# A change to a kernel

A Trainium2 kernel in Tile. Each change is traced through the code before it is run; then its result is given, and at the end why.

## The inputs

From the reference program:

~~~python
D_MODEL = 1024
BATCH = 1
SEQ = 512
DEPTH = 1
EPS = 1e-5
SSD_EXPAND = 2
D_SSD = SSD_EXPAND * D_MODEL
SSD_HEAD_DIM = 64
SSD_HEADS = D_SSD // SSD_HEAD_DIM
SSD_GROUPS = 4
SSD_STATE = 128
SSD_CONV = 4
SSD_CHUNK = 128
D_CONV_IN = D_SSD + 2 * SSD_GROUPS * SSD_STATE
POOL_WINDOWS = (2, 4, 8, 16)
N_POOL_GROUPS = len(POOL_WINDOWS)
D_POOL = D_MODEL
POOL_GROUP_DIM = D_POOL // N_POOL_GROUPS
N_BRANCHES = 2
IN_SPLITS = (D_SSD, D_CONV_IN, SSD_HEADS, D_POOL, N_BRANCHES * D_MODEL)
D_IN_PROJ = sum(IN_SPLITS)
N_EXPERTS = 32
TOP_K = 4
D_EXPERT = D_MODEL
SWIGLU_LIMIT = 7.0
SWIGLU_ALPHA = 1.702
MOE_BLOCK = 128
kernel_name = 'hybrid_ssd_pool_moe_adaln_block'
_first_inputs = setup_inputs
~~~

The reference program's inputs, by name, type and shape:

~~~text
x: float32 [1, 512, 1024]
c: float32 [1, 1024]
w_ada: float32 [1, 1024, 6144]
b_ada: float32 [1, 6144]
norm_mix_w: float32 [1, 1024]
w_in: float32 [1, 1024, 8224]
conv_w: float32 [1, 4, 3072]
conv_b: float32 [1, 3072]
dt_bias: float32 [1, 32]
a_log: float32 [1, 32]
d_skip: float32 [1, 32]
ssd_norm_w: float32 [1, 2048]
w_ssd_out: float32 [1, 2048, 1024]
w_pool: float32 [1, 4, 256, 256]
pool_scale: float32 [1, 1024]
w_pool_out: float32 [1, 1024, 1024]
w_out: float32 [1, 1024, 1024]
norm_ffn_w: float32 [1, 1024]
w_router: float32 [1, 1024, 32]
b_router: float32 [1, 32]
w_gu: float32 [1, 32, 1024, 2048]
b_gu: float32 [1, 32, 2048]
w_down: float32 [1, 32, 1024, 1024]
b_down: float32 [1, 32, 1024]
norm_final_w: float32 [1024]
~~~

## The kernel

This version passes the check below. Parts that the changes do not touch are left out, as marked.

~~~python
from contextlib import ExitStack
import numpy as np
import concourse.bass as bass
import concourse.tile as tile
from concourse import mybir
from concourse._compat import with_exitstack
F32 = mybir.dt.float32
F32R = mybir.dt.float32r
BF16 = mybir.dt.bfloat16
I32 = mybir.dt.int32
U32 = mybir.dt.uint32
AF = mybir.ActivationFunctionType
ALU = mybir.AluOpType
AX = mybir.AxisListType
PSUM = bass.MemoryType.PSUM
DRAM = bass.MemoryType.DRAM
P = 128
D = 1024
T = 512
NB = 4
KD = 8
NH = 32
NE = 32
EPS = 1e-5
# ... lines 25 to 34 stand in the diff
R_N = 128
FIXED, SMALL = 2, 15
# ... lines 37 to 45 stand in the diff
                 probe=None):
    nc = tc.nc
    V, S, G, TE, SP = nc.vector, nc.scalar, nc.gpsimd, nc.tensor, nc.sync
    sb = ctx.enter_context(tc.tile_pool(name="sb", bufs=1))
    pm = ctx.enter_context(tc.tile_pool(name="pm", bufs=4, space=PSUM))
    dr = ctx.enter_context(tc.tile_pool(name="dr", bufs=1, space=DRAM))
    uid = [0]
    def T_(tag, cols_, dt=F32, parts=P):
        uid[0] += 1
        return sb.tile([parts, cols_], dt, tag=tag, name=f"{tag}_{uid[0]}")
    def bank(tag="mm"):
        uid[0] += 1
        return pm.tile([P, 512], F32, tag=tag, name=f"{tag}_{uid[0]}")
    class Halves:
        def __init__(self, tag):
            self.t, self.i = T_(tag, 1024), -1
# ... lines 62 to 65 left out
    class Rot:
        def __init__(self, tags):
            self.tags, self.i = tags, -1
        def __call__(self, cols_=512, dt=F32, parts=P):
            self.i += 1
            return T_(self.tags[self.i % len(self.tags)], cols_, dt, parts)
    def stt(out_, in0, s, in1, op0, op1):
        V.scalar_tensor_tensor(out_, in0, s, in1, op0, op1)
    def tt(out_, in0, in1, op):
        V.tensor_tensor(out_, in0, in1, op=op)
    def split(hi, lo, src):
        S.activation(hi, src, AF.Copy)
        V.tensor_tensor(lo, src, hi.bitcast(F32), op=ALU.subtract)
    cs = T_("cst", C_N)
# ... lines 80 to 86 left out
    ident = cs[:, C_ID:C_ID + P]
    tri = cs[:, C_TRI:C_TRI + P]
    ones = cs[:, C_ONE:C_ONE + P]
    iota = cs[:, C_IOTA:C_IOTA + P]
    iota1 = cs[:, C_IOTA + 1:C_IOTA + 1 + P]
# ... lines 92 to 95 left out
    eps1 = T_("eps1", 1)
# ... lines 97 to 100 left out
    def load(src, tag=None, n=2048):
# ... lines 102 to 105 left out
    def load_split(src, m=2048):
        r = load(src, n=m)
        hi, lo = wh_rot(m, F32R), wl_rot(m, F32R)
# ... lines 109 to 129 left out
    b12 = T_("b12", 512, F32R, parts=64)
# ... lines 131 to 134 left out
    y_d = dr.tile([T + P, D], F32, name="y_d")
    def ada_pe(ws):
        ps = bank("mm")
        for hf in range(2):
            w = ws[hf]
            for k in range(4):
                kk = hf * 4 + k
# ... lines 142 to 145 left out
    def ada_dve(ws):
        acc = acc_rot()
        for hf in range(2):
            w = ws[hf]
            for k in range(4):
                kk = hf * 4 + k
# ... lines 152 to 156 left out
        ps = bank("mm")
        TE.matmul(ps, ones, acc, start=True, stop=False)
# ... lines 159 to 169 left out
        TE.matmul(ssq, ones, sq, start=k == 0, stop=k == KD - 1)
    rstd = T_("q6", 512)
    S.activation(rstd, ssq, AF.Sqrt, bias=eps1, scale=1.0 / D)
# ... lines 173 to 178 left out
        ps = ada_dve(ada_w[j])[0] if j % 2 else ada_pe(ada_w[j])
# ... lines 180 to 191 left out
    def hl(k):
        return hlT[k // 4][:, (k % 4) * 512:(k % 4 + 1) * 512]
    for k in range(KD):
# ... lines 195 to 198 left out
        split(hh(k), hl(k), xk(k))
    def proj(ps, wh, wl):
        for k in range(KD):
            a, b = wh[:, k * P:(k + 1) * P], wl[:, k * P:(k + 1) * P]
            TE.matmul(ps, a, hh(k), start=k == 0, stop=False)
            TE.matmul(ps, a, hl(k), start=False, stop=False)
            TE.matmul(ps, b, hh(k), start=False, stop=k == KD - 1)
    def proj2(pss, wh, wl):
        for k in range(KD):
            for i, ps in enumerate(pss):
                c0 = i * 1024 + k * P
                a, b = wh[:, c0:c0 + P], wl[:, c0:c0 + P]
                TE.matmul(ps, a, hh(k), start=k == 0, stop=False)
                TE.matmul(ps, a, hl(k), start=False, stop=False)
                TE.matmul(ps, b, hh(k), start=False, stop=k == KD - 1)
    i32c = iota[:, 0:NE]
    wrt = T_("wrt", 256)
    GV = T_("GV", NB * NE * 3, BF16)
    GVv = GV.rearrange("p (b e c) -> p b e c", b=NB, e=NE)
    tokc = T_("tokc", 2 + 2 * NB, BF16)
    V.memset(tokc, 0.0)
    V.tensor_copy(tokc[:, 0:1], cs[:, C_P:C_P + 1])
    V.memset(tokc[:, 1:2], 1.0)
    V.tensor_copy(tokc[:, 2:2 + 2 * NB].rearrange("p (b c) -> p b c", c=2)[:, :, 0], cs[:, C_B:C_B + NB])
    bt = T_("bt", 1536, F32R)
# ... lines 224 to 232 stand in the diff
            SP.dma_start(br[r * 32:(r + 1) * 32, :], ball[:, (r // 2) * 1536:(r // 2 + 1) * 1536])
        S.activation(bt, br, AF.Copy)
        for r in (32, 96):
            V.tensor_tensor(bt[r:r + 32, :], br[r:r + 32, :], bt[r:r + 32, :].bitcast(F32), op=ALU.subtract)
    def v3(ap):
        return ap.rearrange("p (c h) -> p c h", c=NB)
    def rowb(o):
        return rw[:, o:o + NH].unsqueeze(1).to_broadcast([P, NB, NH])
    dt, negA, a2 = T_("dt", P), T_("negA", NH), T_("a2", 2 * P)
    ac, dte, eac, cdk = T_("ac", P), T_("dte", P), T_("eac", P), T_("cdk", P)
    AH = T_("AH", 512, F32R, parts=64)
    def make_dt():
        whi, wlo = load_split(wdt, 1024)
        ps = bank("mm")
        proj(ps, whi, wlo)
        dfm = T_("q8", 512, parts=NH)
        S.activation(dfm, ps[0:NH, :], AF.Copy)
        pdt = bank("ss")
        for b in range(NB):
            TE.transpose(pdt[:, b * NH:(b + 1) * NH], dfm[:, b * P:(b + 1) * P], ident[0:NH, 0:NH])
        dx, da, dq, dp = T_("q9", P), T_("q10", P), T_("q11", P), T_("q12", P)
# ... lines 254 to 256 left out
        S.activation(da, da, AF.Exp, scale=-1.0)
        V.tensor_scalar(dq, da, 2.0, None, op0=ALU.add)
        V.reciprocal(dq, dq)
# ... lines 260 to 295 left out
    for gi in range(4):
# ... lines 297 to 302 left out
        pss = [bank("mm") for i in range(2)]
# ... lines 304 to 308 left out
        for i in range(2):
# ... lines 310 to 322 left out
            hi, lo = pph(512, F32R), ppl(512, F32R)
# ... lines 324 to 338 left out
    for jj in range(4):
        whi, wlo = load_split(wpo[jj])
        for i in range(2):
# ... lines 342 to 349 left out
            st = st_rot()
# ... lines 351 to 355 left out
        S.activation(acc, ps, AF.Identity, scale=cwh[:, j * 4 + 3:j * 4 + 4], bias=cwh[:, Q_CB + j:Q_CB + j + 1])
# ... lines 357 to 363 left out
    def hb(src, g8, n, c=None):
# ... lines 365 to 390 left out
    def proj_xs(g):
        Xd, y = T_("S4", 2048), T_("S5", 2048)
        for ii in range(2):
            whi, wlo = load_split(wx[g * 3 + 1 + ii])
            for i2 in range(2):
# ... lines 396 to 398 left out
                xs = cv_rot()
# ... lines 400 to 425 left out
    def ssd(g):
# ... lines 427 to 447 left out
        for hp in range(4):
            py = bank("ss")
            py4 = py.rearrange("p (c h q) -> p c h q", c=NB, h=2)
            for h2 in range(2):
# ... lines 452 to 456 left out
                for c in range(NB):
                    S.activation(dec[:, c * P:(c + 1) * P], pseg[:, c * P:(c + 1) * P], AF.Relu, scale=-1.0,
                                 bias=ac[:, c * NH + hg:c * NH + hg + 1])
# ... lines 460 to 470 left out
        S.activation(ss4, ss4, AF.Sqrt, bias=eps4, scale=1.0 / 512.0)
# ... lines 472 to 475 left out
        for i in range(4):
            pt = bank("ss")
# ... lines 478 to 498 left out
    def add_up(g):
        def f(j, ps):
            st = st_rot()
            S.activation(st, ps, AF.Copy)
            if g == 0:
                G.dma_start(ys_d[j], st)
            else:
                G.dma_start(ys_d[j], st, accum_op=ALU.add)
        return f
    gt_rot, yl_rot = Rot(["q4", "q5", "q6", "q7"]), Rot(["q8", "q9", "q10"])
    def gate(whi, wlo, i):
        ps = bank("mm")
        proj(ps, whi[:, i * 1024:(i + 1) * 1024], wlo[:, i * 1024:(i + 1) * 1024])
        t = gt_rot()
        S.activation(t, ps, AF.Tanh, scale=0.5)
        return t
    mod_d = dr.tile([8, 512], F32, name="mod_d")
# ... lines 516 to 518 left out
        ps, acc = ada_dve([load(wada[4 + r, hf]) for hf in range(2)])
# ... lines 520 to 527 left out
    def router_weights():
        pl_ = bank("ss")
# ... lines 530 to 564 left out
    def last(j, ps):
        SP.dma_start(ysum(j), ys_d[j])
        tt(ysum(j), ysum(j), ps, ALU.add)
    ssd_out(3, last)
    gam = [T_("q11", 512), T_("q12", 512)]
    Af = [T_("q13", 512), T_("q14", 512)]
    sht = T_("y", 1024)
    shf = [sht[:, 0:512], sht[:, 512:1024]]
    gaf = [T_("q8", 512), T_("q9", 512)]
    for n in range(2):
        SP.dma_start(gam[n], mod_d[n].partition_broadcast(P))
        SP.dma_start(shf[n], mod_d[2 + n].partition_broadcast(P))
        scf = acc_rot()
        SP.dma_start(scf, mod_d[4 + n].partition_broadcast(P))
        SP.dma_start(Af[n], nfw[n * 512:(n + 1) * 512].partition_broadcast(P))
        stt(Af[n], scf, 1.0, Af[n], ALU.add, ALU.mult)
        SP.dma_start(gaf[n], mod_d[6 + n].partition_broadcast(P))
    mhT = [T_("S7", 2048, F32R), T_("S8", 2048, F32R)]
    mlT = [T_("r3", 2048, F32R), T_("r4", 2048, F32R)]
    for j in range(KD):
        if j % 2 == 0:
            whi, wlo = load_split(wg[j // 2])
        t = gate(whi, wlo, j % 2)
        stt(t, t, 1.0, ysum(j), ALU.add, ALU.mult)
        tt(t, t, mp(j), ALU.add)
        fs = slice((j % 4) * 512, (j % 4 + 1) * 512)
        split(mhT[j // 4][:, fs], mlT[j // 4][:, fs], t)
    x2t = [T_("S0", 2048), T_("S1", 2048)]
# ... lines 593 to 622 stand in the diff
    ss2, r2 = T_("ss2", 2 * NB), T_("r2", NB)
    lg, mx, ix = T_("lg", NB * NE), T_("mx", NB * 8), T_("ix", NB * 8, U32)
    xr_rot, h_rot = Rot(["q10", "q15", "q16"]), Rot(["S2", "S3"])
    plg = bank("ss")
    def make_h(b):
        h = h_rot(1024)
        for m in range(2):
            ns = slice(m * 512, (m + 1) * 512)
# ... lines 631 to 640 stand in the diff
                ks = slice((k % 4) * 512, (k % 4 + 1) * 512)
                a, bb = w2[k // 4][0][:, ks], w2[k // 4][1][:, ks]
                mo = (k % 4) * 512 + b * P
                mh_, ml_ = mhT[k // 4][:, mo:mo + P], mlT[k // 4][:, mo:mo + P]
                TE.matmul(ps, mh_, a, start=k == 0, stop=False)
                TE.matmul(ps, mh_, bb, start=False, stop=False)
                TE.matmul(ps, ml_, a, start=False, stop=k == KD - 1)
            t = gt_rot()
            tt(t, ps, gam[n], ALU.mult)
            xs = x2[b][:, n * 512:(n + 1) * 512]
            tt(xs, xs, t, ALU.add)
            pt = bank("ss")
            for k in range(4):
                TE.transpose(pt[:, k * P:(k + 1) * P], xs[:, k * P:(k + 1) * P], ident)
            xr = xr_rot()
            S.activation(xr, pt, AF.Copy)
            S.activation(t, xs, AF.Square, accum_out=ss2[:, 2 * b + n:2 * b + n + 1])
            be = slice(b * NE, (b + 1) * NE)
            for k in range(4):
                kk = n * 4 + k
                TE.matmul(plg[:, be], xr[:, k * P:(k + 1) * P], wrt[:, kk * NE:(kk + 1) * NE], start=k == 0, stop=k == 3)
# ... lines 662 to 664 left out
            rb = r2[:, b:b + 1]
            tt(rb, ss2[:, 2 * b:2 * b + 1], ss2[:, 2 * b + 1:2 * b + 2], ALU.add)
            S.activation(rb, rb, AF.Sqrt, bias=eps1, scale=1.0 / D)
# ... lines 668 to 687 left out
        V.tensor_reduce(v3(Mb), ohe, axis=AX.X, op=ALU.add)
# ... lines 689 to 703 left out
        V.tensor_reduce(sm, e4v, axis=AX.X, op=ALU.add)
# ... lines 705 to 707 left out
        V.tensor_reduce(v3(gt), ohe, axis=AX.X, op=ALU.add)
# ... lines 709 to 721 left out
        V.tensor_scalar(lt, kr, kc, None, op0=ALU.is_lt)
        V.tensor_reduce(rc, lt, axis=AX.X, op=ALU.add)
        RM = T_("E", NE, F32R)
        V.tensor_scalar(RM, i32c, rc, None, op0=ALU.is_equal)
# ... lines 726 to 729 left out
    def turn_routing():
        w, RM = rk["w"], rk["RM"].bitcast(F32)
        pt = bank("ss")
# ... lines 733 to 741 left out
    def permute():
# ... lines 743 to 746 left out
        pos = T_("posm", P)
# ... lines 748 to 755 left out
    def overflow_table():
# ... lines 757 to 760 left out
        V.tensor_scalar(nbk, ex, 0.0, None, op0=ALU.is_gt)
        for lim in (128.0, 256.0, 384.0):
            V.tensor_scalar(tmp, ex, lim, None, op0=ALU.is_gt)
# ... lines 764 to 768 left out
        stt(dcap, nbk, -128.0, dcap, ALU.mult, ALU.add)
        tt(tmp[:, 0:NE - 1], deid[:, 1:NE], deid[:, 0:NE - 1], ALU.subtract)
        V.memset(tmp[:, NE - 1:NE], 0.0)
        le = T_("q16", 512)
        lev = le.rearrange("p (u e) -> p u e", u=16)
        tt(lev, ce.unsqueeze(1).to_broadcast([P, 16, NE]), iota[:, 0:16].unsqueeze(2).to_broadcast([P, 16, NE]), ALU.is_le)
        ruf, euf, ubase, eui, novi = T_("ruf", 16), T_("euf", 16), T_("ubase", 16), T_("eui", 16, I32), T_("novi", 1, I32)
        V.tensor_reduce(ruf, lev, axis=AX.X, op=ALU.add)
        V.tensor_scalar(ruf, ruf, float(NE - 1), None, op0=ALU.min)
        V.tensor_copy(novi, ce[:, NE - 1:NE])
        lew = T_("q15", 512)
        lwv = lew.rearrange("p (u e) -> p u e", u=16)
        tt(lwv, lev, dcap.unsqueeze(1).to_broadcast([P, 16, NE]), ALU.mult)
        V.tensor_reduce(ubase, lwv, axis=AX.X, op=ALU.add)
        stt(ubase, iota[:, 0:16], 128.0, ubase, ALU.mult, ALU.add)
        V.tensor_scalar(ubase, ubase, float(room(0)), None, op0=ALU.add)
        tt(lwv, lev, tmp.unsqueeze(1).to_broadcast([P, 16, NE]), ALU.mult)
        V.tensor_reduce(euf, lwv, axis=AX.X, op=ALU.add)
        V.tensor_copy(eui, euf)
        return ruf, euf, ubase, eui, novi
# ... lines 789 to 937 stand in the diff
            ("ec", 2, F32), ("ub", 1, F32), ("eo", NE, F32), ("pu", 4, F32), ("gvu", 12, BF16), ("gvf", 12, F32)))
        V.tensor_copy(ec[:, 0:1], tab["euf"][:, u])
        V.tensor_copy(ec[:, 1:2], tab["ruf"][:, u])
        V.tensor_copy(ub, tab["ubase"][:, u])
        V.tensor_scalar(eo, i32c, ec[:, 1:2], None, op0=ALU.is_equal)
        gvt = T_("q16", 512)
        pv = gvt[:, 0:P].rearrange("p (b e) -> p b e", b=NB)
        tt(pv, rk["pos"], eo.unsqueeze(1).to_broadcast([P, NB, NE]), ALU.mult)
        V.tensor_reduce(pu, pv, axis=AX.X, op=ALU.add)
        V.tensor_scalar(pu, pu, ub, None, op0=ALU.subtract)
        gvx = gvt[:, P:P + 384].rearrange("p (b c e) -> p b c e", b=NB, c=3)
        for b in range(NB):
            tt(gvx[:, b], GVv[:, b].rearrange("p e c -> p c e"), eo.unsqueeze(1).to_broadcast([P, 3, NE]), ALU.mult)
        V.tensor_reduce(gvf.rearrange("p (b c) -> p b c", c=3), gvx, axis=AX.X, op=ALU.add)
        V.tensor_copy(gvu, gvf)
        eT = T_("eT", 2, F32R)
        V.tensor_scalar(eT, cs[:, C_PM:C_PM + 2], ec[:, 0:1], None, op0=ALU.is_equal)
        return dict(pos=lambda b: pu[:, b:b + 1], gv=lambda b: gvu[:, b * 3:(b + 1) * 3], sel=eT[:, 0:1], **weights(ev))
    order = order_of_ranks()
    big = order.index(NE - 1)
    tab, wts = {}, {}
    def pos_of(u):
        pv = posv if u < FIXED else rk["pos"]
        return lambda b: pv[:, b, order[u]:order[u] + 1]
    def gv_of(u):
        return lambda b: GVv[:, b, order[u], :]
    def sel_of(u):
        return rk["RM"][:, order[u]:order[u] + 1]
    def weights_of(u):
        if u not in wts:
            wts[u] = weights(order[u] if u < FIXED else
                             SP.value_load(rk["eidi"][0:1, order[u]:order[u] + 1], min_val=0, max_val=NE - 1))
# ... lines 970 to 1077 stand in the diff
        SP.dma_start(fin[n], nfin[n * 512:(n + 1) * 512].partition_broadcast(P))
    o_rot = Rot(["r0", "r1", "r2", "bc0"])
    rf = T_("rf", NB)
    ots = [o_rot(1024) for b in range(NB)]
    for b in range(NB):
        rb = rf[:, b:b + 1]
        S.activation(ots[b], t0[b], AF.Square, accum_out=rb)
        S.activation(rb, rb, AF.Sqrt, bias=eps1, scale=1.0 / D)
        V.reciprocal(rb, rb)
        for n in range(2):
            ns = slice(n * 512, (n + 1) * 512)
            stt(ots[b][:, ns], t0[b][:, ns], rb, fin[n], ALU.mult, ALU.mult)
        SP.dma_start(out[b * P:(b + 1) * P, :], ots[b])
def _consts():
    c = np.zeros((P, C_ALL), np.float32)
    i = np.arange(P)
    c[:, C_ID:C_ID + P] = np.eye(P)
    c[:, C_TRI:C_TRI + P] = i[:, None] <= i[None, :]
    c[:, C_STRI:C_STRI + P] = i[:, None] < i[None, :]
    c[:, C_ONE:C_ONE + P] = 1.0
    c[:, C_IOTA:C_IOTA + P + 1] = np.arange(P + 1)[None, :]
    c[:, C_E:C_E + 32] = (i[:, None] % 32) == np.arange(32)[None, :]
    for g in range(4):
        c[:, C_RC + g * 16:C_RC + (g + 1) * 16] = 1.0 / np.minimum(np.arange(16) + 1, 2 << g)
    c[:, C_P], c[:, C_NP] = i, -i
    c[:, C_P5] = i + 512
    c[:, C_PM:C_PM + 2] = (i % 32)[:, None]
    c[:, C_B:C_B + 4] = np.arange(4) * P - 512
    key = np.arange(NE)
# ... lines 1107 to 1112 stand in the diff
def _layout(i):
    A = np.ascontiguousarray
    def tiles(w):
        return w.reshape(KD, P, w.shape[1] // P, P).transpose(2, 1, 0, 3)
    def pairs(t):
        return t.reshape(-1, 2, P, 1024).transpose(0, 2, 1, 3).reshape(-1, P, 2048)
# ... lines 1119 to 1122 left out
    fcol = lambda v: v.reshape(-1, P).T
    cols = np.concatenate([
        i["conv_w"][0].reshape(4, 24, P).transpose(2, 1, 0).reshape(P, 96), fcol(i["conv_b"][0]),
        fcol(i["ssd_norm_w"][0]), fcol(i["pool_scale"][0]), fcol(i["norm_mix_w"][0]), fcol(i["c"][0]),
        fcol(i["norm_ffn_w"][0])], axis=1)
    rows = np.concatenate([i["a_log"][0], i["dt_bias"][0], i["d_skip"][0], i["b_router"][0]])
    order = [t for g in range(4) for t in (16 + g, 20 + g, 4 * g, 4 * g + 1, 4 * g + 2, 4 * g + 3)]
    d = dict(
        cst=_consts(), cols=A(cols), rows=rows,
        xt=A(x), xf=A(x.T.reshape(2, 4, P, T).transpose(0, 2, 1, 3).reshape(2, P, 2048)),
        wada=A(halves(i["w_ada"][0])), bada=A(i["b_ada"][0].reshape(12, 512)),
        wx=A(pairs(tiles(w_in[:, 2048:5120])[order])),
        wz=A(halves(w_in[:, 0:2048]).reshape(8, P, 2048)),
        wdt=A(np.pad(w_in[:, 5120:5152].reshape(KD, P, NH).transpose(1, 0, 2), ((0, 0), (0, 0), (0, P - NH))).reshape(P, 1024)),
        wu=A(pairs(tiles(w_in[:, 5152:6176]))),
# ... lines 1138 to 1145 left out
        wgu=A(i["w_gu"][0]), wdn=A(i["w_down"][0]))
# ... lines 1147 to 1149 left out
def kernel(**inputs):
# ... lines 1151 to 1154 left out
    args = [nc.dram_tensor(f"in_{n}", arrays[n].shape, mybir.dt.from_np(arrays[n].dtype), kind="ExternalInput").ap()
            for n in _NAMES]
    args.append(nc.dram_tensor("out_0", (T, D), F32, kind="ExternalOutput").ap())
# ... lines 1158 to 1161 left out
~~~

## The check

Each version is built for the chip and then run in the instruction-level simulator with its race detector on. The run must end, and the outputs must be finite and agree with the reference within bounds. A version can fail by a data race, a semaphore race, a deadlock, NaN or inf, wrong values, a read of memory that it has not written, or a refusal by the build. The simulator fills memory that was never written with NaN and refuses most reads of bytes that still belong to an earlier tile. Tile gives a tile its slot at its first write; tiles of one tag take their slots in the order in which the code first writes them, while other ready work may be reordered; a deadlock over slots is found when the kernel is built.

## Change 1, to the kernel above

~~~diff
--- before.py
+++ after.py
@@ -25,10 +25,10 @@
 LIM = 7.0
 ALPHA = 1.702
 C_ID, C_TRI, C_ONE, C_IOTA, C_RC, C_P, C_P5, C_B, C_PM, C_NP = 0, 128, 256, 384, 513, 577, 578, 579, 583, 585
-C_KR, C_KC, C_BD, C_CAP = 586, 618, 619, 623
-C_N = 655
-C_STRI, C_E = 655, 783
-C_ALL = 815
+C_KR, C_KC, C_BD, C_CAP, C_H = 586, 618, 619, 623, 655
+C_N = 656
+C_STRI, C_E = 656, 784
+C_ALL = 816
 Q_CW, Q_CB, Q_SN, Q_PS, Q_NM, Q_C, Q_NF = 0, 96, 120, 136, 144, 152, 160
 Q_N = 168
 R_AL, R_DB, R_DS, R_BR = 0, 32, 64, 96
@@ -37,9 +37,9 @@
 def room(r):
     return 192 if r == NE - 1 else 64 if FIXED <= r < FIXED + SMALL else P
 def order_of_ranks():
-    small, full = list(range(FIXED, FIXED + SMALL)), list(range(FIXED + SMALL, NE - 1))
-    mixed = [r for p in zip(small, full) for r in p] + small[len(full):]
-    return list(range(FIXED)) + mixed[:13] + [NE - 1] + mixed[13:]
+    s, f = iter(range(FIXED, FIXED + SMALL)), iter(range(FIXED + SMALL, NE - 1))
+    kinds = [s, s] + [f, s] * 5 + [None, s] + [f, s] * 5 + [f] * 4 + [s, s]
+    return list(range(FIXED)) + [next(k) if k else NE - 1 for k in kinds]
 @with_exitstack
 def hybrid_block(ctx: ExitStack, tc: tile.TileContext, cst, cols, rows, xt, xf, wada, bada,
                  wx, wz, wdt, wu, wg, wso, wpl, wpo, wo, nfw, nfin, wr, ball, wgu, wdn, out,
@@ -224,9 +224,8 @@
     def early():
         zt = T_("q15", 512)
         V.memset(zt, 0.0)
-        for r in range(5):
-            for n in range(2):
-                G.dma_start(y_d[r * P:(r + 1) * P, n * 512:(n + 1) * 512], zt)
+        for n in range(2):
+            G.dma_start(y_d[T:T + P, n * 512:(n + 1) * 512], zt)
         SP.dma_start(wrt, wr)
         br = raw(1536)
         for r in range(4):
@@ -593,30 +592,31 @@
     x2 = [x2t[b // 2][:, (b % 2) * D:(b % 2 + 1) * D] for b in range(NB)]
     for b in range(NB):
         SP.dma_start(x2[b], xt[b * P:(b + 1) * P, :])
-    eh_rot, el_rot = Rot(["S4", "wh0", "wh1"]), Rot(["S5", "wl0", "wl1"])
-    first = ["bc0", "r0", "r1", "r2", "bc0", "S7", "S8", "r3", "r4", "S0", "S1"]
-    ring = ["r0", "r1", "r2", "bc0", "r3", "r4", "S0", "S1"]
-    nload = [0]
+    ring = ["bc0", "S4", "S5", "r0", "r1", "r2", "S7", "S8", "r3", "r4", "S0", "S1"]
+    nload = [0, 0]
+    raws, wsp = [], []
+    def fetch(src, view=None, **kw):
+        t = ring.pop(0)
+        if t not in ("S7", "S8"):
+            ring.append(t)
+        r = T_(t, 2048)
+        SP.dma_start(r if view is None else r.rearrange(view, **kw), src)
+        raws.append(r)
     def eload(src, view=None, **kw):
-        i = nload[0]
-        nload[0] += 1
-        r = T_(first[i] if i < len(first) else ring[(i - len(first)) % len(ring)], 2048)
-        if i in late_loads:
-            V.tensor_copy(r[:, 0:1], sts[0]["xe"][:, 0:1])
-        rv = r if view is None else r.rearrange(view, **kw)
-        for d, s in zip([rv[j] for j in range(len(src))] if isinstance(src, list) else [rv], src if isinstance(src, list) else [src]):
-            SP.dma_start(d, s)
-        hi, lo = eh_rot(2048, F32R), el_rot(2048, F32R)
-        if i in late_splits:
-            V.tensor_copy(hi[:, 0:1], sts[0]["ixf"])
-            V.tensor_copy(lo[:, 0:1], sts[0]["ixf"])
+        if not raws:
+            fetch(src, view, **kw)
+        return raws.pop(0)
+    def esplit(r):
+        if not wsp:
+            wsp.extend([T_(f"w{p}{i}", 2048, F32R) for i in range(2)] for p in "hl")
+        i, o = nload[1] // 2 % 2, nload[1] % 2 * 1024
+        nload[1] += 1
+        hi, lo = (w[i][:, o:o + 1024] for w in wsp)
         split(hi, lo, r)
         return hi, lo
-    late_loads, late_splits = (7, 8, 9, 10), (1, 2)
     sts, xs_ = {}, {}
     ahead = []
     h_d = dr.tile([T, D], F32, name="h_d")
-    x2_d = dr.tile([T, D], F32, name="x2_d")
     xet = T_("S6", 2048)
     G.memset(xet, 0.0)
     xe2 = [xet[:, 0:D], xet[:, D:2 * D]]
@@ -631,10 +631,15 @@
             stt(h[:, ns], x2[b][:, ns], r2[:, b:b + 1], Af[m], ALU.mult, ALU.mult)
             tt(h[:, ns], h[:, ns], shf[m], ALU.add)
         S.dma_start(h_d[b * P:(b + 1) * P, :], h)
+    def prefetch(i0, i1):
+        for i in range(i0, i1):
+            e, k = (0, i) if i < KD else (1, i - KD)
+            fetch(wgu[e, k * P:(k + 1) * P, :])
+    prefetch(0, 3)
     for n in range(2):
         w2 = [load_split(wo[n * 2 + hf]) for hf in range(2)]
-        if n == 0:
-            ahead.append(eload(wgu[0, 0:P, :]))
+        if n == 1:
+            prefetch(3, 6)
         for b in range(NB):
             ps = bank("mm")
             for k in range(KD):
@@ -789,149 +794,161 @@
     x_rot, a_rot = Rot(["S2", "S3"]), Rot(["S7", "S8"])
     g_rot, t_rot, l_rot = Rot(["q4", "q5"]), Rot(["q6", "q7"]), Rot(["q10", "q15"])
     class Op:
-        def __init__(self, hi, lo, m):
-            self.hi, self.lo, self.m = hi, lo, m
-        def h(self, k):
-            return self.hi[:, k * self.m:(k + 1) * self.m]
-        def l(self, k):
-            return self.lo[:, k * self.m:(k + 1) * self.m]
-    def op_of(rot, m):
-        t = rot(2048, F32R)
-        return Op(t[:, 0:KD * m], t[:, KD * m:2 * KD * m], m)
-    def slots(i, pos, m, xe):
-        s4 = T_(("q13", "q14")[i % 2 if i != "x" else 0], 4 * P, BF16)
+        def __init__(self, t, half):
+            self.t, self.half = t, half
+            if half:
+                self.c = [t[:, k % 4 * P + k // 4 * 64:k % 4 * P + k // 4 * 64 + 64] for k in range(KD)]
+            else:
+                self.h, self.l = ([t[:, r * 1024 + k * P:r * 1024 + (k + 1) * P] for k in range(KD)] for r in range(2))
+    def op_of(rot, half):
+        return Op(rot(512) if half else rot(2048, F32R), half)
+    h_d2, y_d2 = (d.rearrange("t (h n) -> (t h) n", h=2) for d in (h_d, y_d))
+    def slots(i, pos, half, xe):
+        s4 = T_(("a2", "wrt")[i % 2 if i != "x" else 0], 4 * P, BF16)
         for b in range(NB):
-            V.tensor_scalar(s4[:, b * m:(b + 1) * m], iota1[:, 0:m], pos(b), None, op0=ALU.is_equal)
+            o = s4[:, b * P:(b + 1) * P]
+            if half:
+                V.tensor_scalar(o.rearrange("p (h m) -> p h m", h=2), iota1[:, 0:64].unsqueeze(1).to_broadcast([P, 2, 64]),
+                                pos(b), None, op0=ALU.is_equal)
+            else:
+                V.tensor_scalar(o, iota1, pos(b), None, op0=ALU.is_equal)
         ps = bank("ss")
         for b in range(NB):
-            sb_ = s4[:, b * m:(b + 1) * m]
-            TE.matmul(ps[0:m, 0:2], sb_, tokc[:, 0:2], start=b == 0, stop=False)
-            TE.matmul(ps[0:m, 0:2], sb_, tokc[:, 2 + 2 * b:4 + 2 * b], start=False, stop=b == NB - 1)
-        n = i if i == "x" else i % 4
-        ix_ = T_(f"ixs_{n}", 1)
-        stt(ix_[0:m, :], ps[0:m, 1:2], cs[0:m, C_NP:C_NP + 1], cs[0:m, C_P5:C_P5 + 1], ALU.mult, ALU.add)
-        tt(ix_[0:m, :], ps[0:m, 0:1], ix_[0:m, :], ALU.add)
+            sb_ = s4[:, b * P:(b + 1) * P]
+            TE.matmul(ps[:, 0:2], sb_, tokc[:, 0:2], start=b == 0, stop=False)
+            TE.matmul(ps[:, 0:2], sb_, tokc[:, 2 + 2 * b:4 + 2 * b], start=False, stop=b == NB - 1)
+        n = i if i == "x" else i % 6
+        ix_ = T_(f"ixs_{n}", 2)
+        stt(ix_[:, 0:1], ps[:, 1:2], cs[:, C_NP:C_NP + 1], cs[:, C_P5:C_P5 + 1], ALU.mult, ALU.add)
+        tt(ix_[:, 0:1], ps[:, 0:1], ix_[:, 0:1], ALU.add)
+        if half:
+            stt(ix_[:, 1:2], ix_[:, 0:1], 2.0, cs[:, C_H:C_H + 1], ALU.mult, ALU.add)
         idx = T_(f"idx_{n}", 1, I32)
-        V.tensor_copy(idx[0:m, :], ix_[0:m, :])
-        G.indirect_dma_start(xe[0:m, :], None, h_d, bass.IndirectOffsetOnAxis(ap=idx[0:m, :], axis=0),
-                             bounds_check=T - 1, oob_is_err=False)
-        return dict(s4=s4, ps=ps, idx=idx[0:m, :], ixf=ix_, xe=xe, n=n, m=m)
+        V.tensor_copy(idx, ix_[:, 1:2] if half else ix_[:, 0:1])
+        src, lim, xe = (h_d2, 2 * T - 1, xe[:, 0:512]) if half else (h_d, T - 1, xe)
+        G.indirect_dma_start(xe, None, src, bass.IndirectOffsetOnAxis(ap=idx, axis=0), bounds_check=lim, oob_is_err=False)
+        return dict(s4=s4, ps=ps, idx=idx, ixf=ix_[:, 0:1], xe=xe, n=n, half=half)
     def slot_gates(st, gv, ps=None):
-        m, ps = st["m"], ps or st["ps"]
+        ps = ps or st["ps"]
         for b in range(NB):
-            TE.matmul(ps[0:m, 2:5], st["s4"][:, b * m:(b + 1) * m], gv(b), start=b == 0, stop=b == NB - 1)
-        g = T_(f"gate_{st['n']}", 1)
-        V.tensor_reduce(g[0:m, :], ps[0:m, 2:5], axis=AX.X, op=ALU.add)
-        st["gate"] = g[0:m, :]
-    def turn(st, x):
-        xe, m = st["xe"], st["m"]
-        nk = 512 // m
-        for n in range(KD // nk):
-            pt = bank("ss")
-            for k in range(nk):
-                kk = n * nk + k
-                TE.transpose(pt[:, k * m:(k + 1) * m], xe[0:m, kk * P:(kk + 1) * P], ident[0:m, 0:m])
-            a, b = x.hi[:, n * 512:(n + 1) * 512], x.lo[:, n * 512:(n + 1) * 512]
+            TE.matmul(ps[:, 2:5], st["s4"][:, b * P:(b + 1) * P], gv(b), start=b == 0, stop=b == NB - 1)
+        st["gate"] = T_(f"gate_{st['n']}", 1)
+        V.tensor_reduce(st["gate"], ps[:, 2:5], axis=AX.X, op=ALU.add)
+    def turn_tile(src, tag="ss"):
+        pt = bank(tag)
+        for k in range(4):
+            TE.transpose(pt[:, k * P:(k + 1) * P], src[:, k * P:(k + 1) * P], ident)
+        return pt
+    def turn(st, rot):
+        x = op_of(rot, st["half"])
+        if st["half"]:
+            S.activation(x.t, turn_tile(st["xe"], "mm"), AF.Copy)
+            return x
+        for n in range(2):
+            pt = turn_tile(st["xe"][:, n * 512:(n + 1) * 512], "mm")
+            a, b = x.t[:, n * 512:(n + 1) * 512], x.t[:, 1024 + n * 512:1024 + (n + 1) * 512]
             S.activation(a, pt, AF.Copy)
             tt(b, pt, a.bitcast(F32), ALU.subtract)
         return x
-    def three(ps, x, k, bh, bl, stop):
-        o = ps[0:x.m, :]
-        TE.matmul(o, x.h(k), bh, start=False, stop=False)
-        TE.matmul(o, x.h(k), bl, start=False, stop=False)
-        TE.matmul(o, x.l(k), bh, start=False, stop=stop)
-    def bias(ps, m, sel, n):
-        r, c = n // 3 * 64, n % 3 * 512
-        TE.matmul(ps[0:m, :], sel[r:r + 64, :].to_broadcast([64, m]), bt[r:r + 64, c:c + 512], start=True, stop=False)
-    def up(x, sel, wsrc, hooks):
-        ps = [bank("mm") for _ in range(4)]
-        for n in range(4):
-            bias(ps[n], x.m, sel, n)
+    def rows_of(ps, n):
+        return ps[n // 2][n % 2 * 64:n % 2 * 64 + 64, :]
+    def biases(x, ps, sel, n0):
+        for n in range(len(ps) * (2 if x.half else 1)):
+            r, c = (n0 + n) // 3 * 64, (n0 + n) % 3 * 512
+            out_, m = (rows_of(ps, n), 64) if x.half else (ps[n], P)
+            TE.matmul(out_, sel[r:r + 64, :].to_broadcast([64, m]), bt[r:r + 64, c:c + 512], start=True, stop=False)
+    def products(x, ps, k, hl, o, n0=0):
+        stop = k == KD - 1
+        if x.half:
+            for i in range(2):
+                TE.matmul(rows_of(ps, n0 + i), x.c[k], hl[:, o + i * 512:o + (i + 1) * 512], start=False, stop=stop)
+            return
+        hi, lo = hl
+        for i in range(2):
+            p, h, l = ps[n0 + i], hi[:, i * 512:(i + 1) * 512], lo[:, i * 512:(i + 1) * 512]
+            TE.matmul(p, x.h[k], h, start=False, stop=False)
+            TE.matmul(p, x.h[k], l, start=False, stop=False)
+            TE.matmul(p, x.l[k], h, start=False, stop=stop)
+    def pieces(r, full):
+        for o in (0, 1024):
+            yield o, esplit(r[:, o:o + 1024]) if full else None
+    def up(xs, sel, wsrc, hooks):
+        pss = [[bank("ss" if i else "mm") for _ in range(2 if x.half else 4)] for i, x in enumerate(xs)]
+        for x, ps in zip(xs, pss):
+            biases(x, ps, sel, 0)
         for k in range(KD):
-            hi, lo = ahead.pop(0) if ahead else eload(wsrc(k))
-            for n in range(4):
-                ns = slice(n * 512, (n + 1) * 512)
-                three(ps[n], x, k, hi[:, ns], lo[:, ns], k == KD - 1)
+            r = eload(wsrc(k))
+            for o, hl in ahead.pop(0) if ahead else pieces(r, not xs[0].half):
+                for x, ps in zip(xs, pss):
+                    products(x, ps, k, r if x.half else hl, o, o // 512)
             for f in hooks.get(k, ()):
                 f()
-        return ps
-    def up_half(xs, sel, wsrc, half, hooks):
-        ps = [[bank("mm") for _ in range(2)] for _ in xs]
-        for x, p in zip(xs, ps):
-            for g in range(2):
-                bias(p[g], x.m, sel, 2 * g + half)
+        return pss
+    def down(aTs, sel, wsrc, hooks):
+        pss = [[bank("ss") for _ in range(1 if aT.half else 2)] for aT in aTs]
+        for aT, ps in zip(aTs, pss):
+            biases(aT, ps, sel, 4)
         for c in range(4):
-            hi, lo = eload([wsrc(c * 2 + k2, half) for k2 in range(2)], "p (k g n) -> k p g n", k=2, g=2)
-            for k2 in range(2):
-                k = c * 2 + k2
-                for x, p in zip(xs, ps):
-                    for g in range(2):
-                        ns = slice((k2 * 2 + g) * 512, (k2 * 2 + g + 1) * 512)
-                        three(p[g], x, k, hi[:, ns], lo[:, ns], k == KD - 1)
+            r = eload(wsrc(c), "p (k d) -> p k d", k=2)
+            for k2, (o, hl) in enumerate(pieces(r, not aTs[0].half)):
+                for aT, ps in zip(aTs, pss):
+                    products(aT, ps, c * 2 + k2, r if aT.half else hl, o)
             for f in hooks.get(c, ()):
                 f()
-        return ps
-    def act(pg, pl_, aT, n, tag="ss"):
-        m = aT.m
-        g, t, l = g_rot()[0:m, :], t_rot()[0:m, :], l_rot()[0:m, :]
-        V.tensor_scalar(g, pg[0:m, :], LIM, None, op0=ALU.min)
+        return pss
+    def act_rows(pg, pl_):
+        g, t, l = g_rot(), t_rot(), l_rot()
+        V.tensor_scalar(g, pg, LIM, None, op0=ALU.min)
         S.activation(t, g, AF.Tanh, scale=ALPHA / 2)
-        V.tensor_scalar(l, pl_[0:m, :], LIM, -LIM, op0=ALU.min, op1=ALU.max)
+        V.tensor_scalar(l, pl_, LIM, -LIM, op0=ALU.min, op1=ALU.max)
         stt(t, t, 1.0, g, ALU.add, ALU.mult)
         stt(l, l, 1.0, t, ALU.add, ALU.mult)
-        pt = bank(tag)[:, 0:4 * m]
-        for k in range(4):
-            TE.transpose(pt[:, k * m:(k + 1) * m], l[:, k * P:(k + 1) * P], ident[0:m, 0:m])
-        a, b = aT.hi[:, n * 4 * m:(n + 1) * 4 * m], aT.lo[:, n * 4 * m:(n + 1) * 4 * m]
+        return l
+    def act_turn(l, aT, n):
+        pt = turn_tile(l)
+        if aT.half:
+            S.activation(aT.t, pt, AF.Copy, scale=0.5)
+            return
+        a, b = aT.t[:, n * 512:(n + 1) * 512], aT.t[:, 1024 + n * 512:1024 + (n + 1) * 512]
         S.activation(a, pt, AF.Copy, scale=0.5)
         stt(b, pt, 0.5, a.bitcast(F32), ALU.mult, ALU.subtract)
-    def down(aTs, sel, wsrc, hooks):
-        ps = [[bank("ss") for _ in range(2)] for _ in aTs]
-        for aT, p in zip(aTs, ps):
-            for n in range(2):
-                bias(p[n], aT.m, sel, 4 + n)
-        for c in range(4):
-            hi, lo = eload(wsrc(c), "p (k d) -> p k d", k=2)
-            for k2 in range(2):
-                k = c * 2 + k2
-                for aT, p in zip(aTs, ps):
-                    for n in range(2):
-                        ns = slice(k2 * 1024 + n * 512, k2 * 1024 + (n + 1) * 512)
-                        three(p[n], aT, k, hi[:, ns], lo[:, ns], k == KD - 1)
-            for f in hooks.get(c, ()):
-                f()
-        return ps
-    def send(ps, st):
-        m, y = st["m"], T_("y", 1024)
-        for n in range(2):
-            S.activation(y[0:m, n * 512:(n + 1) * 512], ps[n][0:m, :], AF.Copy, scale=st["gate"])
-        G.indirect_dma_start(y_d, bass.IndirectOffsetOnAxis(ap=st["idx"], axis=0), y[0:m, :], None,
-                             bounds_check=T + P - 1, compute_op=ALU.add)
+    def acts(ps, aT):
+        h = len(ps) // 2
+        return [lambda n=n: act_turn(act_rows(ps[n], ps[n + h]), aT, n) for n in range(h)]
+    def send(ps, st, tag="y"):
+        half, y = st["half"], T_(tag, 512 if st["half"] else 1024)
+        for n, p in enumerate(ps):
+            yn = y[:, n * 512:(n + 1) * 512]
+            S.activation(yn, p, AF.Copy, scale=st["gate"])
+            G.tensor_tensor(yn, yn, gaf2[0] if half else gaf[n], op=ALU.mult)
+        dst, lim = (y_d2, 2 * (T + P) - 1) if half else (y_d, T + P - 1)
+        G.indirect_dma_start(dst, bass.IndirectOffsetOnAxis(ap=st["idx"], axis=0), y, None, bounds_check=lim, compute_op=ALU.add)
     def spread(ps, st):
-        m = st["m"]
-        c, sT, y = x_rot(2048, F32R), T_(("q10", "q15")[st["n"] % 2], 512, F32R), T_("y", 1024)
-        V.tensor_scalar(sT[0:m, :], io512[0:m, :], st["ixf"][0:m, :], None, op0=ALU.is_equal)
-        for n in range(2):
-            yn = y[0:m, n * 512:(n + 1) * 512]
-            stt(yn, ps[n][0:m, :], st["gate"], gaf[n][0:m, :], ALU.mult, ALU.mult)
-            split(c[0:m, n * 512:(n + 1) * 512], c[0:m, 1024 + n * 512:1024 + (n + 1) * 512], yn)
-        return sT, c, m
+        half, w = st["half"], 512 * len(ps)
+        c, sT, y = x_rot(2 * w, F32R), T_(("q10", "q15")[st["n"] % 2], 512, F32R), T_("y", w)
+        V.tensor_scalar(sT, io512[0], st["ixf"], None, op0=ALU.is_equal)
+        for n, p in enumerate(ps):
+            ns = slice(n * 512, (n + 1) * 512)
+            stt(y[:, ns], p, st["gate"], gaf2[0] if half else gaf[n], ALU.mult, ALU.mult)
+            split(c[:, ns], c[:, w + n * 512:w + (n + 1) * 512], y[:, ns])
+        if half:
+            return [(sT[n * 64:(n + 1) * 64, :], [c[n * 64:(n + 1) * 64, r * 512:(r + 1) * 512] for r in range(2)]) for n in range(2)]
+        return [(sT, [c[:, r * 1024 + n * 512:r * 1024 + (n + 1) * 512] for r in range(2)]) for n in range(2)]
     def gather_up(parts):
         for b in range(NB):
             for n in range(2):
                 ps = bank("mm")
-                for i, (sT, c, m) in enumerate(parts):
-                    s_ = sT[0:m, b * P:(b + 1) * P]
-                    TE.matmul(ps, s_, c[0:m, n * 512:(n + 1) * 512], start=i == 0, stop=False)
-                    TE.matmul(ps, s_, c[0:m, 1024 + n * 512:1024 + (n + 1) * 512], start=False, stop=i == len(parts) - 1)
+                for i, p in enumerate(parts):
+                    sT, cr = p[n]
+                    for r in range(2):
+                        TE.matmul(ps, sT[:, b * P:(b + 1) * P], cr[r], start=i + r == 0, stop=r == 1 and i == len(parts) - 1)
                 tn = t0[b][:, n * 512:(n + 1) * 512]
                 tt(tn, tn, ps, ALU.add)
     def weights(e):
         def of(w, lo_, hi_):
             return w[e, lo_:hi_, :] if isinstance(e, int) else w[bass.ds(e, 1), lo_:hi_, :].squeeze(0)
         return dict(wu=lambda k: of(wgu, k * P, (k + 1) * P),
-                    wd=lambda c: of(wdn, c * 256, (c + 1) * 256).rearrange("(k p) d -> p k d", p=P),
-                    wh=lambda k, half: of(wgu, k * P, (k + 1) * P).rearrange("p (g h n) -> p g h n", g=2, h=2)[:, :, half, :])
+                    wd=lambda c: of(wdn, c * 256, (c + 1) * 256).rearrange("(k p) d -> p k d", p=P))
     def tabled(u):
         ev = SP.value_load(tab["eui"][0:1, u], min_val=0, max_val=NE - 1)
         ec, ub, eo, pu, gvu, gvf = (T_(n, c, d) for n, c, d in (
@@ -970,108 +987,102 @@
         return wts[u]
     def prep(u):
         if u < NE:
-            sts[u] = slots(u, pos_of(u), min(room(order[u]), P), xe2[u % 2])
+            sts[u] = slots(u, pos_of(u), room(order[u]) == 64, xe2[u % 2])
             if u >= FIXED:
                 slot_gates(sts[u], gv_of(u))
     def turned(u):
         if u < NE:
-            xs_[u] = [turn(sts[u], op_of(x_rot, sts[u]["m"]))]
+            xs_[u] = [turn(sts[u], x_rot)]
     def prep_x():
-        pu = T_("pu", 4)
+        pu, xx = T_("pu", 4), T_("q16", 512)
+        G.memset(xx, 0.0)
         V.tensor_scalar(pu, rk["pos"][:, :, NE - 1], 128.0, None, op0=ALU.subtract)
-        sts["x"] = slots("x", lambda b: pu[:, b:b + 1], 64, xe2[big % 2])
+        sts["x"] = slots("x", lambda b: pu[:, b:b + 1], True, xx)
         slot_gates(sts["x"], gv_of(big))
     def turned_x():
-        xs_[big].append(turn(sts["x"], Op(T_("q12", 512, F32R), T_("b12", 512, F32R), 64)))
+        xs_[big].append(turn(sts["x"], Rot(["q12"])))
     def first_gates():
         for u in range(FIXED):
             slot_gates(sts[u], gv_of(u), bank("ss"))
-    io512 = T_("q11", 512)
+    gaf2, io512 = [], []
     def late():
         tab.update(zip(("ruf", "euf", "ubase", "eui", "novi"), overflow_table()))
+        gaf2.append(T_("q13", 512))
+        for n in range(2):
+            S.dma_start(gaf2[0][n * 64:(n + 1) * 64, :], mod_d[6 + n].partition_broadcast(64))
+        io512.append(T_("q14", 512))
         for b in range(NB):
-            V.tensor_scalar(io512[:, b * P:(b + 1) * P], iota, float(b * P), None, op0=ALU.add)
+            V.tensor_scalar(io512[0][:, b * P:(b + 1) * P], iota, float(b * P), None, op0=ALU.add)
     prep(0)
+    prefetch(6, 10)
     for b in range(NB):
-        S.dma_start(x2_d[b * P:(b + 1) * P, :], x2[b])
+        SP.dma_start(y_d[b * P:(b + 1) * P, :], x2[b])
+        if b % 2:
+            prefetch(10 + b // 2, 11 + b // 2)
     gates()
     rank()
+    ahead.append(list(pieces(raws[0], True)))
     turned(0)
-    extra = {0: {1: [lambda: prep(1)], 2: [turn_routing], 4: [permute], 5: [lambda: turned(1)], 6: [first_gates, lambda: prep(2)]},
+    extra = {0: {1: [lambda: prep(1)], 2: [turn_routing], 4: [permute], 6: [first_gates, lambda: prep(2)]},
              1: {6: [late]}}
-    prev, parts = None, []
-    pend = []
+    prev, parts, pend, begin = None, [], [], []
     for u in range(NE + 1):
         if u == NE - 1:
             t0t = [T_("S0", 2048), T_("S1", 2048)]
             t0 = [t0t[b // 2][:, (b % 2) * D:(b % 2 + 1) * D] for b in range(NB)]
-            ring[:] = ["r0", "r1", "r2", "bc0", "r3", "r4"]
-        hooks, cont = {}, None
+            ring[:] = [t for t in ring if t not in ("S0", "S1")]
+        hooks = {}
         if u < NE:
             w, sel = weights_of(u), sel_of(u)
-            pre = {}
+            pre = {k: list(f) for k, f in extra.get(u, {}).items()}
             if u != 0:
-                pre = {2: [lambda: prep(u + 2)], 5: [lambda: turned(u + 1)]}
-            for k, f in extra.get(u, {}).items():
-                pre[k] = pre.get(k, []) + f
-            if u == big - 1:
-                pre[6] = [prep_x]
+                pre.setdefault(0, []).append(lambda: prep(u + 2))
+            if u == big - 2:
+                pre.setdefault(4, []).append(prep_x)
             if pend:
                 pre[1] = pend + pre.get(1, [])
                 pend = []
+            for n, f in enumerate(begin):
+                pre[n] = [f] + pre.get(n, [])
+            begin = []
+            pss = up(xs_[u], sel, w["wu"], pre)
+            aTs = [op_of(a_rot, xs_[u][0].half)]
+            hooks = {n: [f] for n, f in enumerate(acts(pss[0], aTs[0]))}
             if u == big:
-                xs = xs_[u]
-                aTs = [op_of(a_rot, P), Op(T_("AH", 512, F32R), T_("q16", 512, F32R), 64)]
-                pre = {1: [lambda: prep(u + 2)]}
-                psh = up_half(xs, sel, w["wh"], 0, pre)
-                hooks = {i: [lambda i=i: act(psh[i][0], psh[i][1], aTs[i], 0)] for i in range(2)}
-                def cont():
-                    p1 = up_half(xs, sel, w["wh"], 1, {1: [lambda: turned(u + 1)]})
-                    for i in range(2):
-                        act(p1[i][0], p1[i][1], aTs[i], 1)
-            else:
-                ps = up(xs_[u][0], sel, w["wu"], pre)
-                aTs = [op_of(a_rot, xs_[u][0].m)]
-                tag = "mm" if u == big + 1 else "ss"
-                hooks = {n: [lambda n=n, ps=ps, a=aTs[0]: act(ps[n], ps[n + 2], a, n, tag)] for n in range(2)}
+                aTs.append(op_of(Rot(["b12"]), True))
+                lx = act_rows(*pss[1])
+                hooks[0].insert(0, lambda: act_turn(lx, aTs[1], 0))
+            hooks[2] = hooks.get(2, []) + [lambda: turned(u + 1)]
             if u == big - 1:
-                hooks[2] = [turned_x]
+                hooks[3] = hooks.get(3, []) + [turned_x]
         if u == NE - 1:
             for b in range(NB):
-                yt = T_(("q12", "b12")[b % 2], 512), T_(("q13", "q14")[b % 2], 512)
-                G.dma_start(t0[b], x2_d[b * P:(b + 1) * P, :])
-                for n in range(2):
-                    G.dma_start(yt[n], y_d[b * P:(b + 1) * P, n * 512:(n + 1) * 512])
-                    tn = t0[b][:, n * 512:(n + 1) * 512]
-                    G.tensor_tensor(yt[n], yt[n], gaf[n], op=ALU.mult)
-                    G.tensor_tensor(tn, tn, yt[n], op=ALU.add)
+                G.dma_start(t0[b], y_d[b * P:(b + 1) * P, :])
         if prev is None:
-            for f in hooks.values():
-                f[0]()
+            ls = [act_rows(pss[0][n], pss[0][n + 2]) for n in range(2)]
+            begin = [lambda n=n, l=l, a=aTs[0]: act_turn(l, a, n) for n, l in enumerate(ls)]
+            turned(1)
         else:
             v, aT0 = prev
             psd = down(aT0, sel_of(v), weights_of(v)["wd"], hooks)
-            if u < NE - 1:
+            if u >= NE - 1:
+                parts.append(spread(psd[0], sts[v]))
+            else:
                 send(psd[0], sts[v])
                 if len(psd) > 1:
-                    pend.append(lambda p=psd[1]: send(p, sts["x"]))
-            else:
-                parts.append(spread(psd[0], sts[v]))
-        if cont:
-            cont()
+                    pend.append(lambda p=psd[1]: send(p, sts["x"], "q16"))
         if u < NE:
             prev = (u, aTs)
     gather_up(parts)
     nov = nc.values_load(tab["novi"][0:1, 0:1], min_val=0, max_val=15)
     with tc.For_i(0, nov, 1) as i:
         w = tabled(bass.ds(i, 1))
-        st = slots(0, w["pos"], P, xe2[0])
+        st = slots(0, w["pos"], False, xe2[0])
         slot_gates(st, w["gv"])
-        x = turn(st, op_of(x_rot, P))
-        ps = up(x, w["sel"], w["wu"], {})
-        aT = op_of(a_rot, P)
-        for n in range(2):
-            act(ps[n], ps[n + 2], aT, n)
+        x = turn(st, x_rot)
+        aT = op_of(a_rot, False)
+        for f in acts(up([x], w["sel"], w["wu"], {})[0], aT):
+            f()
         gather_up([spread(down([aT], w["sel"], w["wd"], {})[0], st)])
     fin = [T_("q12", 512), T_("b12", 512)]
     for n in range(2):
@@ -1107,6 +1118,7 @@
     key[:FIXED] -= 40000 * (FIXED - key[:FIXED])
     c[:, C_KR:C_KR + NE] = key
     c[:, C_KC] = key[i % 32]
+    c[:, C_H] = i >= 64
     c[:, C_BD:C_BD + 4] = (i // 32)[:, None] == np.arange(4)
     c[:, C_CAP:C_CAP + NE] = [room(r) for r in range(NE)]
     return c
~~~

### Trace

1. The diff in order.
   - Constants: `C_H` at column 655, `C_N` 656, `C_STRI` and `C_E` shifted by one, and `_consts` fills `C_H`.
   - `order_of_ranks`: a new interleave.
   - `early`: only rows T..T+P of `y_d` are zeroed.
   - Loader: `fetch`, `eload`, `esplit`, with a ring of 12 tags and persistent `wsp` tiles on wh0, wh1, wl0, wl1. The ordering copies and `x2_d` go.
   - `prefetch` before and inside the `n` loop.
   - `Op`, `slots`, `turn`, `biases`, `products`, `up`, `down`, `acts`, `send`, `spread`, `gather_up`: a 64-slot expert now fills 128 partitions, with two feature halves.
   - Main loop: hooks moved, `y_d` seeded from `x2`, `begin`, and the big expert handled by one `up`.

2. Ranks. `kinds` has 2+10+2+10+4+2 = 30 entries. Its `s` count is 2+5+1+5+2 = 15 and its `f` count 5+5+4 = 14, with one None. The ranges give 15 and 14 (17..30). With two fixed ranks the total is 32 and `big` = 14. Ranks at u = 13, 15, 30 and 31 are half. `next` never runs dry.

3. Does a half slot address the right token and half? `iota1[:, 0:64]` is compared twice, so partitions p and p+64 hold the same slot. `ix_[:,0:1]` is the token, or 512+p when empty. `ix_[:,1:2]` is 2·ix plus `C_H`. A filled slot gives row 2t+h of `h_d2`. Empties give 1024..1150 even and 1153..1279 odd: all distinct, at most `2 * (T + P) - 1` = 1279. In the gather the limit 1023 skips them. The bytes kept were written by `G.memset(xet, 0.0)`, an older gather, or `G.memset(xx, 0.0)`; their gate is zero. Scatter rows are unique, as the Trainium skill demands on the DMA page.

4. Do the half layouts agree? `turn_tile` puts feature k·128+q of slot p<64 at column k·128+p, and feature 512+k·128+q at k·128+64+p. `Op.c` takes `k % 4 * P + k // 4 * 64`. For k=0 that is 0, for k=3 it is 384, for k=7 it is 448. These match. In `up`, o=1024 gives n0=2, so `rows_of(ps,2)` is bank 1 rows 0–63. `act_rows(ps[0], ps[1])` therefore pairs gate and linear columns 0–511 above and 512–1023 below. `down` uses biases n=4,5 (row 64, columns 512 and 1024) on one bank. `gaf2` rows 0–63 hold the first half and 64–127 the second. Consistent.

5. Do the two groups in one bank clear each other's bits? Each bias has `start=True` on 64 partitions. The Trainium skill (PSUM) says the clear covers the bank on written quadrants only, so quadrants 0–1 and 2–3 stay apart. For bank 1, n=2 reads rows 0–63 of `bt` and n=3 rows 64–127, so two row tiles write one bank at disjoint quadrants. The measured collision in that skill page is on one bank × quadrant, although AWS's sentence names the whole bank. The measured rule leaves this clean; some doubt remains.

6. Operand legality. Half products take F32 `x.c[k]` and F32 raw `r`; both sides agree. The bias takes F32R `sel` and `bt`, now with output at partition 64; 64 is a legal column tile. The Trainium skill notes float32r forces `col_grp` but states no refusal at this start. `G.tensor_tensor(yn, yn, gaf...)` touches SBUF only. `spread` and `act_turn` each read one PSUM tensor.

7. Loader, first trips. `prefetch(0,3)` takes bc0, S4, S5, `prefetch(3,6)` takes r0, r1, r2, `prefetch(6,10)` takes S7, S8, r3, r4, and then S0 and S1 follow. Could S7 overwrite `mhT`? It is a new tile of the tag, so it waits for the last `n=1` matmul, traced earlier. S0 is fetched after b=1, when both `y_d` stores from x2t[0] are traced; S1 after b=3. Up(0) pops eight raws and up(1) four, of expert 1: `(1, i - KD)` matches. The raw tags of `load` are left out; the verdict cannot rest on whether bc0 is among them.

8. `esplit`: nload 0,1,2,3 give (0,0), (0,1024), (1,0), (1,1024), then repeat; reuse is ordered as accesses of one tile. `ahead` holds both pieces of raws[0], and `eload` pops the same raw. Matching.

9. Slot lifetimes. s4 tags a2 and wrt are 256×4 = 1024 bytes, equal to 512 bf16. wrt is first reused by prep(1), after the router matmuls. `first_gates` at hook 6 precedes prep(2), so the s4 of 0 is still live. prep(u+2) runs at hook 0 of u, while turned(u) was traced in u-1, so `xe2[u % 2]` is free. idx by n%6 outlives the send at u+1. aT(0) on S7 is first written in up(1), after raw 6 was consumed.

10. PSUM slots. Full `up` holds four mm. `turned(u+1)` at hook 2 takes mm after both acts, at hooks 0 and 1, have read them. At u=0 `act_rows` reads all four before `turned(1)`. At u=14 the x group adds two ss; prep adds one, and `act_rows(*pss[1])` frees two before `down`. At u=15 `down` holds 2+1 ss and one turn: four of four, each turn bank read before the next. The pending bank passes to u=16 hook 1, and prep at hook 0 needs one more. No cycle appears.
    For l_rot at u=14, lx takes slot A, act 0 slot B, and act 1 slot A again; lx is turned first by `insert(0`.

11. Residual. `y_d` rows 0..511 come from `x2`, the spare rows from `zt`. Sends through v=29 finish by u=30, and the pended x send is at u=16. The load of t0 at u=31 is traced after all of them. v=30 and 31 go through `spread` and `gather_up`, where each `n` uses one 64-row slice of `sT` and `c`. S0 and S1 leave the ring and no raw is outstanding.

12. Space. cst goes from 2620 to 2624 bytes, within the same 32-byte padding. Six new small tags add 192 bytes. Growth is small and the total cannot be formed.

13. Weighing. No step reached a certain fault. The riskiest new access is the bias at `ps[n // 2][n % 2 * 64:...]`, F32R at partition 64 with two row tiles in one bank. The disjoint quadrants of `rows_of` close it. Residual risks are a build refusal there and the unseen raw tags. The forecast is a pass.

Verdict before the run: it passes the check (chance of passing: 68 in 100).

### Result

The version deadlocked.

~~~text
DeadlockException: Deadlock detected!
Tile q14_856_5692 (needed by I-5693, InstTensorScalarPtr from kernel.py::1015) is waiting for a slot of tag 'q14' of pool 'sb' (bufs=1); all of that tag's slots are held by q14_669_4390.
Tile q13_855_5689 (needed by I-5690, InstDMACopy from kernel.py::1012) is waiting for a slot of tag 'q13' of pool 'sb' (bufs=1); all of that tag's slots are held by q13_668_4389.
Tile lg_808_5315 (needed by I-5666, InstMemset from kernel.py::772) is waiting for a slot of tag 'lg' of pool 'sb' (bufs=1); all of that tag's slots are held by lg_712_4703.
Tile S0_786_5184 (needed by I-5185, InstDMACopy from kernel.py::603) is waiting for a slot of tag 'S0' of pool 'sb' (bufs=1); all of that tag's slots are held by S0_707_4692.
Tile S1_787_5188 (needed by I-5189, InstDMACopy from kernel.py::603) is waiting for a slot of tag 'S1' of pool 'sb' (bufs=1); all of that tag's slots are held by S1_708_4693.
Tile S5_844_5636 (needed by I-5637, InstDMACopy from kernel.py::603) is waiting for a slot of tag 'S5' of pool 'sb' (bufs=1); all of that tag's slots are held by S5_718_4711.
Tile r1_861_5720 (needed by I-5721, InstDMACopy from kernel.py::603) is waiting for a slot of tag 'r1' of pool 'sb' (bufs=1); all of that tag's slots are held by r1_748_4911.
Tile r0_857_5697 (needed by I-5698, InstDMACopy from kernel.py::603) is waiting for a slot of tag 'r0' of pool 'sb' (bufs=1); all of that tag's slots are held by r0_747_4909.
Tile r2_711_4702 (needed by I-4955, InstTensorTensor from kernel.py::75) is waiting for a slot of tag 'r2' of pool 'sb' (bufs=1); all of that tag's slots are held by r2_749_4913.
Tile r3_871_5786 (needed by I-5787, InstDMACopy from kernel.py::603) is waiting for a slot of tag 'r3' of pool 'sb' (bufs=1); all of that tag's slots are held by r3_784_5178.
Tile r4_874_5811 (needed by I-5812, InstDMACopy from kernel.py::603) is waiting for a slot of tag 'r4' of pool 'sb' (bufs=1); all of that tag's slots are held by r4_785_5180.
[cut]
~~~

## Trying a fix

The message says `r2_711_4702`, needed by I-4955, waits for the slot that `r2_749_4913` holds; its end is cut. Tile 711 is the statistics tile of `T_("r2", NB)`, created just before `lg_712`. Tile 749 is a weight tile: `prefetch(3, 6)` at `n == 1` takes `r0`, `r1`, `r2`. That fetch writes tag `r2` before `tt(rb, ...)` first writes the statistics. The weight tile is freed by `up(0)` at k=5, which needs `h_d`, hence `make_h`, hence those statistics: a cycle. Formerly `r2` was first fetched in `up(0)`. The `prefetch(3, 6)` line set it off. The waits on `q13`, `q14`, `lg`, `S0` and `S1` follow. The statistics need a tag outside the ring; `rf`, also `NB` wide and used only at the end in printed code, keeps the prefetch and adds no space.

~~~diff
--- before.py
+++ after.py
@@ -621,5 +621,5 @@
     G.memset(xet, 0.0)
     xe2 = [xet[:, 0:D], xet[:, D:2 * D]]
-    ss2, r2 = T_("ss2", 2 * NB), T_("r2", NB)
+    ss2, r2 = T_("ss2", 2 * NB), T_("rf", NB)
     lg, mx, ix = T_("lg", NB * NE), T_("mx", NB * 8), T_("ix", NB * 8, U32)
     xr_rot, h_rot = Rot(["q10", "q15", "q16"]), Rot(["S2", "S3"])
~~~

With the statistics on `rf`, the first `tt(rb, ...)` no longer waits for a weight tile, so `make_h`, routing and `up(0)` can run and free the ring. The final `rf` tile has the same width and comes long after the last read of the statistics, so space does not grow. Among the other printed tags no second name meets a live ring tile. Remaining risk is a fault hidden until now: PSUM halves, half-row scatter, or a cycle in the cut lines. Chance of passing: 77 in 100.

The patched version was refused by the build.

~~~text
DOES NOT COMPILE: (Matmult: I-5849)Source Kernel "kernel:"File "kernel.py",line 859 [INTERNAL_ERROR] [NCC_IXCG864] ISA check failed
 6# 0x000056120346D59B in bin/walrus_driver
[cut]
~~~

### A second try, on top of the first

The first try's cause was right: no deadlock is reported, and a refusal it hid now shows. Matmult I-5849, at line 859, fails the ISA check NCC_IXCG864; the rest is cut. Counted from the diff's hunk that starts at 794, line 859 is the `TE.matmul` in `biases`. Its `sel` and `bt` are F32R. The change's `rows_of` sends odd `n` of a half expert to rows 64 to 127; the older bias always wrote from partition 0, also with 64 rows. The Trainium skill's page PSUM says float32r forces `col_grp` to 0xf, all four column groups, which likely cannot start at column tile 64. Trace step 6 doubted this start, then let it pass. The repair reads half experts' bias operands as F32, the dtype of their `products`; other F32R outputs printed start at 0.

~~~diff
--- before.py
+++ after.py
@@ -857,5 +857,8 @@
             r, c = (n0 + n) // 3 * 64, (n0 + n) % 3 * 512
             out_, m = (rows_of(ps, n), 64) if x.half else (ps[n], P)
-            TE.matmul(out_, sel[r:r + 64, :].to_broadcast([64, m]), bt[r:r + 64, c:c + 512], start=True, stop=False)
+            a, b = sel[r:r + 64, :], bt[r:r + 64, c:c + 512]
+            if x.half:
+                a, b = a.bitcast(F32), b.bitcast(F32)
+            TE.matmul(out_, a.to_broadcast([64, m]), b, start=True, stop=False)
     def products(x, ps, k, hl, o, n0=0):
         stop = k == KD - 1
~~~

With F32 operands nothing forces all column groups, so a bias may start at partition 64, as the half products must. The selector is 0 or 1 and both parts of the bias are kept, so values stand. No tile or byte is added. Risks: F32 with the zero-step broadcast `sel` at row and column tile 64, two row tiles in one bank, and half-row gathers or accumulating scatters whose results no run has yet shown. Chance of passing: 77 in 100.

The patched version passed the check.

The pass confirms both patches together: the statistic no longer shares a ring tag, and the half-expert bias is accepted with F32 operands at partition 64, though the patched version was not run on a chip. It does not prove that the forced `col_grp` is the reason for the refusal. The faults are cured, not silenced. Only the F32R form of the half-expert biases is given up; prefetch and half layout stay.

## Why change 1 failed

Two rules decide the case. Tile gives a slot at the first write, as stated with the check, and pool `sb` has `bufs=1`. A load that is written first therefore keeps the slot until its consumer has run, and that consumer must not depend on another owner of the tag that is still unwritten. Before the change only bc0 was loaded ahead; `first` gave r2 to the fourth `eload`, inside `up(0)`, after the statistic's last read in `make_h`.

The second rule concerns the bias operands. The build refused the F32R matmul of `biases` and accepted it once the half experts read the same bytes as F32. The Trainium skill (PSUM) says that float32r forces `col_grp`, which fits an output that may not start at partition 64, but the runs show only that the operand dtype decides. Before the change each bias wrote `ps[0:m, :]`, from partition 0.

On a chip. The build stops while the instructions are being ordered, so no program exists and nothing reaches a chip.

The trace in hindsight. Step 7 went wrong first. It listed "`prefetch(3,6)` takes r0, r1, r2" and asked about earlier owners only for S7, S0, S1 and bc0. Step 9, on slot lifetimes, left out the statistic, and step 10 looked for cycles only among the PSUM banks and the `l_rot` slots. The unchanged line `ss2, r2 = T_("ss2", 2 * NB), T_("r2", NB)` was printed. The statistic's first write adds the `ss2` columns of both passes, so it belongs to `n == 1`, whose `b` loop follows that prefetch. This showed the order of first writes reversed.

Step 6 named the second fault and let it pass: it noted that float32r forces `col_grp`, then took the absence of a stated refusal as permission for a start at partition 64. Step 13 gave the disjoint quadrants as closing that access. They answer whether one group clears another's bits, not whether the instruction is legal. It did keep a build refusal there as a residual risk, and that risk came true once the deadlock was gone.

The counts of ranks, half-slot columns and small tags hold on recount.

To carry over. When loads into rotating tags are moved earlier, list every tile that shares each tag, small ones included, and compare first writes in code order. Where the tag has one slot, a load that now precedes another owner's first write deadlocks if its consumer depends on that owner. When an output moves to a new start partition, check separately that the operand dtype is legal there; disjoint quadrants do not settle it.
